# A change to a kernel

A Trainium2 kernel in Tile for eight cores. Each change is traced through the code before it is run; then its result is given, and at the end why.

## The inputs

From the reference program:

~~~python
D_MODEL = 1024
BATCH = 1
SEQ = 1024
DEPTH = 1
CHUNK = 64
D_MIX = D_MODEL
D_HGRN = D_MIX // 2
D_CONV = D_MIX - D_HGRN
HGRN_HEAD_DIM = 128
HGRN_HEADS = D_HGRN // HGRN_HEAD_DIM
CONV_WIDTH = 3
CONV_GROUPS = 8
EPS = 1e-6
IN_COLS = 4 * D_HGRN + 4 * D_CONV
kernel_name = "hgrn2_shortconv_parallel_hybrid"
_drawn_inputs = setup_float32
def setup_float32(seed: int = 0) -> dict:
    key = jax.random.key(0)
    ks = jax.random.split(key, 9)
    f32 = jnp.float32
    x = jax.random.normal(ks[0], (BATCH, SEQ, D_MODEL), f32)
    norm_gain = 1.0 + 0.02 * jax.random.normal(ks[1], (DEPTH, D_MODEL), f32)
    w_in = jax.random.normal(ks[2], (DEPTH, D_MODEL, IN_COLS), f32) * D_MODEL ** -0.5
    lb_logits = 1.0 + 0.1 * jax.random.normal(ks[3], (DEPTH + 1, D_HGRN), f32)
    conv_w = jax.random.normal(ks[4], (DEPTH, CONV_WIDTH, D_CONV), f32) * CONV_WIDTH ** -0.5
    hgrn_norm_gain = 1.0 + 0.02 * jax.random.normal(ks[5], (DEPTH, D_HGRN), f32)
    conv_norm_gain = 1.0 + 0.02 * jax.random.normal(ks[6], (DEPTH, D_CONV), f32)
    w_out = jax.random.normal(ks[7], (DEPTH, D_MIX, D_MODEL), f32) * D_MIX ** -0.5
    final_norm_gain = 1.0 + 0.02 * jax.random.normal(ks[8], (D_MODEL,), f32)
    return {"x": x, "norm_gain": norm_gain, "w_in": w_in, "lb_logits": lb_logits,
            "conv_w": conv_w, "hgrn_norm_gain": hgrn_norm_gain,
            "conv_norm_gain": conv_norm_gain, "w_out": w_out,
            "final_norm_gain": final_norm_gain}
def setup_float32(seed=0):
    import zlib
    import numpy as np
    out = dict(_drawn_inputs(seed))
    spreads = {}
    factors = {}
    for name, (base, spread) in spreads.items():
        noise = np.random.default_rng([zlib.crc32(name.encode()), seed]).standard_normal(out[name].shape)
        drawn = base * np.exp(spread * noise) if base else spread * noise
        out[name] = __import__('jax').numpy.asarray(drawn.astype(out[name].dtype))
    for name, factor in factors.items():
        out[name] = (out[name] * factor).astype(out[name].dtype)
    return out
def setup_inputs():
    return {k: jnp.asarray(v).astype(jnp.bfloat16) for k, v in setup_float32(0).items()}
~~~

## The kernel

This version passes the check below.

~~~python
import ml_dtypes
import numpy as np
import concourse.bass as bass
import concourse.tile as tile
from concourse import mybir
from concourse.kernels.custom_comms.operand import DstId, remote_transfer
from concourse.libnrt import (
    TRN2_NUM_CORES_PER_NODE,
    PhysicalAddress,
    get_dma_mask_from_physical,
    logical_to_physical_core_id,
)
NODE = TRN2_NUM_CORES_PER_NODE
FP = mybir.dt.float32
BF = mybir.dt.bfloat16
ACT = mybir.ActivationFunctionType
ALU = mybir.AluOpType
P = 128
T = 512
EPS = 1e-6
def input_shard_spec():
    heads = ("core_b", "hbm")
    return {
        "x": (None, "core_a", None),
        "lb_logits": (None, heads),
        "conv_w": (None, None, heads),
        "hgrn_norm_gain": (None, heads),
        "conv_norm_gain": (None, heads),
    }
def _peer(node, lg, rank):
    src = logical_to_physical_core_id(lg, node, trn_type="TRN2")
    dst = logical_to_physical_core_id(lg - lg % 8 + rank, node, trn_type="TRN2")
    pa = PhysicalAddress.from_phys(dst)
    return DstId(rid=pa.rid, pnc=pa.pnc), get_dma_mask_from_physical(src, dst)
def _pick(mask, taken, n):
    free = [e for e in range(16) if (mask & ~taken) >> e & 1][:n]
    assert len(free) == n
    return sum(1 << e for e in free)
def kernel(tc: tile.TileContext, ins: dict, outs: list) -> None:
    nc = tc.nc
    x = ins["x"][0]
    w_in = ins["w_in"][0]
    w_out = ins["w_out"][0]
    out = outs[0][0]
    eye = np.eye(P, dtype=np.float32)
    s = np.arange(P)
    tri = (s[:, None] <= s[None, :]).astype(np.float32)
    blk = (s[:, None] // 64 == s[None, :] // 64).astype(np.float32) / 64.0
    ctab = nc.inline_tensor(np.concatenate([eye, tri, blk], axis=1).astype(ml_dtypes.bfloat16), name="ctab")
    with (
        tc.sbuf_pool(name="sb", bufs=1) as sb,
        tc.psum_pool(name="ps", bufs=8) as ps,
    ):
        def bank(shape, dt=FP, name="bank"):
            return ps.tile(shape, dt, name=name, tag="bank")
        xt = []
        for m in range(4):
            xm = sb.tile([P, 1024], BF, name=f"x{m}")
            nc.sync.dma_start(out=xm[:], in_=x[m * P : (m + 1) * P, :])
            xt.append(xm)
        rows = sb.tile([16, P], BF, name="rows")
        cst = sb.tile([P, 384], BF, name="cst")
        nc.vector.memset(rows[:], 0.0)
        nc.scalar.dma_start(out=rows[0:8, :], in_=ins["norm_gain"][0].rearrange("(r c) -> r c", c=P))
        nc.scalar.dma_start(out=cst[:], in_=ctab[:, :])
        nc.scalar.dma_start(out=rows[10:12, :], in_=ins["lb_logits"][:, :])
        nc.gpsimd.dma_start(out=rows[8:9, :], in_=ins["hgrn_norm_gain"][:, :])
        nc.gpsimd.dma_start(out=rows[9:10, :], in_=ins["conv_norm_gain"][:, :])
        nc.gpsimd.dma_start(out=rows[12:15, :], in_=ins["conv_w"][0])
        ident = cst[:, 0:128]
        tri_m = cst[:, 128:256]
        blkones = cst[:, 256:384]
        pid = nc.sync.partition_id()
        h_s = pid % 4
        col = dict(q=0, f=1, i=2, za=3, u=4, b=5, c=6, zb=7)
        order = ["f", "i", "q", "u", "c", "b", "za", "zb"]
        w_v = w_in.rearrange("(k p) c -> p k c", p=P)
        W = {}
        for g in order:
            wg = sb.tile([P, 8, P], BF, name=f"w_{g}")
            nc.sync.dma_start(out=wg[:], in_=w_v[:, :, bass.ds(h_s * P + col[g] * 512, P)])
            W[g] = wg
        wo = sb.tile([P, 8, 1024], BF, name="wo")
        for q4 in range(2):
            nc.sync.dma_start(
                out=wo[:, 4 * q4 : 4 * q4 + 4, :],
                in_=w_out[512 * q4 : 512 * (q4 + 1), :].rearrange("(k p) d -> p k d", p=P),
            )
        xr = sb.tile([P, 1024], BF, name="xr")
        nc.sync.dma_start(out=xr[:], in_=x[bass.ds(h_s * P, P), :])
        fg = sb.tile([P, 1024], BF, name="fg")
        nc.sync.dma_start(out=fg[:], in_=ins["final_norm_gain"][None, :].to_broadcast([P, 1024]))
        xh = sb.tile([2, 1024], BF, name="xh")
        s_in = sb.tile([P, P], BF, name="s_in")
        mix_in = sb.tile([P, 4, 2, P], BF, name="mix_in")
        rowbuf = sb.tile([P, 8, 1024], BF, name="rowbuf")
        mix_a = sb.tile([P, T], BF, name="mix_a")
        mix_b = sb.tile([P, T], BF, name="mix_b")
        yo = sb.tile([P, 1024], BF, name="yo")
        coll = tc.collective(
            replica_groups=[list(range(8))],
            shared_outs=[xh[:], s_in[:], mix_in[:], rowbuf[:]],
            sems=11,
        )
        cc = coll.__enter__()
        sem_x, sem_s, sem_b, sem_a = cc.sems[:4]
        sem_o = [None] + list(cc.sems[4:])
        def arms():
            for arm in tc.SwitchCoreId([mybir.EngineType.Pool], n=4 * NODE):
                yield arm.node_id_4 & 1, arm.logical, arm.logical % 8
        zero = sb.tile([P, P], BF, name="zero")
        nc.gpsimd.memset(zero[:], 0.0)
        zrow = sb.tile([2, 1024], BF, name="zrow")
        nc.gpsimd.memset(zrow[:], 0.0)
        ones = sb.tile([P, P], BF, name="ones")
        nc.vector.memset(ones[:], 1.0 / P)
        nhalf = sb.tile([P, 1], FP, name="nhalf")
        nc.vector.memset(nhalf[:], -0.5)
        epst = sb.tile([P, 1], FP, name="epst")
        nc.vector.memset(epst[:], EPS)
        reset = sb.tile([P, 2, P], BF, name="reset")
        nc.vector.memset(reset[:], 1.0)
        nc.vector.memset(reset[:, :, 0:1], 0.0)
        sc = sb.tile([P, 4, P], BF, name="sc")
        nc.vector.memset(sc[:], 0.0)
        par = sb.tile([P, 16], FP, name="par")
        lbd = sb.tile([P, 4], FP, name="lbd")
        nfb = sb.tile([P, 1], FP, name="nfb")
        gain_a, gain_b = par[:, 8:9], par[:, 9:10]
        fa, fb = lbd[:, 2:3], lbd[:, 3:4]
        cw = par[:, 12:15]
        hT = sb.tile([P, 8, T], BF, name="hT")
        ss = sb.tile([P, 4], FP, name="ss")
        rs = sb.tile([P, 4], FP, name="rs")
        xn = [sb.tile([P, 1024], BF, name=f"xn{m}") for m in range(4)]
        junk = [sb.tile([P, 1024], BF, name=f"junk{m}") for m in range(4)]
        ms = tc.manual_schedule(engines={mybir.EngineType.Activation, mybir.EngineType.PE})
        ms.__enter__()
        nc.scalar.preload_act_table_set("silu_and_others")
        def stat(m):
            if m % 2 == 0:
                nc.scalar.activation(junk[m][:], xt[m][:], ACT.Square, accum_out=ss[:, m : m + 1])
            else:
                nc.vector.scalar_tensor_tensor(
                    junk[m][:], xt[m][:], 1.0, xt[m][:], ALU.mult, ALU.mult, accum_out=ss[:, m : m + 1])
            nc.vector.tensor_scalar(rs[:, m : m + 1], ss[:, m : m + 1], 1.0 / 1024, EPS, ALU.mult, ALU.add)
            nc.gpsimd.tensor_tensor(rs[:, m : m + 1], rs[:, m : m + 1], nhalf[:], ALU.pow)
            nc.vector.tensor_scalar(xn[m][:], xt[m][:], rs[:, m : m + 1], None, ALU.mult)
        def params():
            pp = bank([P, 16], BF)
            nc.tensor.transpose(pp[:], rows[:], cst[0:16, 0:16])
            nc.vector.tensor_copy(par[:], pp[:])
            nc.vector.tensor_sub(lbd[:, 0:1], par[:, 10:11], par[:, 11:12])
            nc.scalar.activation(lbd[:, 1:2], lbd[:, 0:1], ACT.Tanh, scale=0.5)
            nc.vector.tensor_scalar(lbd[:, 2:3], lbd[:, 1:2], 0.25, 0.75, ALU.mult, ALU.add)
            nc.vector.tensor_scalar(lbd[:, 3:4], lbd[:, 1:2], -0.25, 0.25, ALU.mult, ALU.add)
            nc.vector.tensor_scalar(nfb[:], fb, -1.0, None, ALU.mult)
        def trans(pair):
            for kq in range(2):
                tp = bank([P, 4, 256], BF)
                for k4 in range(4):
                    k = kq * 4 + k4
                    for mm in range(2):
                        nc.tensor.transpose(
                            tp[:, k4, mm * P : (mm + 1) * P], xn[pair * 2 + mm][:, k * P : (k + 1) * P], ident)
                for k4 in range(4):
                    k = kq * 4 + k4
                    dst = hT[:, k, pair * 256 : (pair + 1) * 256]
                    if k % 2 == 0:
                        nc.vector.tensor_scalar(dst, tp[:, k4, :], par[:, k : k + 1], None, ALU.mult)
                    else:
                        nc.scalar.activation(dst, tp[:, k4, :], ACT.Copy, scale=par[:, k : k + 1])
        def proj_k(acc, g, ks, rhs):
            for k in ks:
                nc.tensor.matmul(acc, W[g][:, k, :], rhs(k), start=(k == 0), stop=(k == 7))
        def full(k):
            return hT[:, k, :]
        def proj(g):
            acc = bank([P, T])
            proj_k(acc[:], g, range(8), full)
            return acc
        stat(0)
        stat(1)
        stat(2)
        stat(3)
        params()
        for node, lg, r in arms():
            dst, mask = _peer(node, lg, r ^ 4)
            cc.remote_dma_fused([remote_transfer(
                dst_ids=[dst], dma_engine_mask=_pick(mask, 0, 2), remote_sem=sem_x.sem,
                src=xn[3][126:128, :] if r < 4 else zrow[:], dst=xh[:])])
        cc.wait_inc(sem_x, 2, acquire=[xh[:]])
        f_ps = bank([P, T])
        th = sb.tile([P, T], FP, name="th")
        lf = sb.tile([P, T], FP, name="lf")
        kk = sb.tile([P, T], FP, name="kk")
        b = sb.tile([P, 4, P], FP, name="b")
        be = sb.tile([P, 4, P], FP, name="be")
        enb = sb.tile([P, T], FP, name="enb")
        eb = sb.tile([P, 4, P], FP, name="eb")
        kinv = sb.tile([P, T], BF, name="kinv")
        for hf in range(2):
            trans(hf)
            sl = slice(hf * 256, (hf + 1) * 256)
            for k in range(8):
                nc.tensor.matmul(f_ps[:, sl], W["f"][:, k, :], hT[:, k, sl], start=(k == 0), stop=(k == 7))
            nc.scalar.activation(th[:, sl], f_ps[:, sl], ACT.Tanh, scale=0.5)
        nc.scalar.preload_act_table_set("natural_log_exp_and_others")
        flat = lambda ap: ap.rearrange("p a c -> p (a c)")
        for hf in range(2):
            sl = slice(hf * 256, (hf + 1) * 256)
            s2 = slice(hf * 2, hf * 2 + 2)
            nc.scalar.activation(lf[:, sl], th[:, sl], ACT.Ln, bias=fa, scale=fb)
            nc.vector.tensor_scalar(kk[:, sl], th[:, sl], nfb[:], fb, ALU.mult, ALU.add)
            nc.vector.tensor_tensor_scan(flat(b[:, s2, :]), flat(reset[:]), lf[:, sl], 0.0, ALU.mult, ALU.add)
            nc.vector.tensor_tensor(be[:, s2, :], b[:, s2, :], b[:, s2, 63:64].to_broadcast([P, 2, P]), ALU.subtract)
        for hf in range(2):
            sl = slice(hf * 256, (hf + 1) * 256)
            s2 = slice(hf * 2, hf * 2 + 2)
            nc.scalar.activation(enb[:, sl], flat(be[:, s2, :]), ACT.Exp, scale=-1.0)
            nc.vector.tensor_mul(kinv[:, sl], kk[:, sl], enb[:, sl])
        nc.scalar.activation(flat(eb[:]), flat(be[:]), ACT.Exp)
        e63 = sb.tile([P, 4], FP, name="e63")
        nc.scalar.activation(e63[:], b[:, :, 63], ACT.Exp)
        G = sb.tile([P, 4], FP, name="G")
        nc.vector.tensor_mul(G[:, 0:3], eb[:, 0:3, 127], e63[:, 1:4])
        pf = sb.tile([P, 4], FP, name="pf")
        nc.vector.tensor_copy(pf[:, 0:1], e63[:, 0:1])
        for m in range(1, 4):
            nc.vector.tensor_mul(pf[:, m : m + 1], pf[:, m - 1 : m], G[:, m - 1 : m])
        v_ps = bank([P, 4, P])
        for m in range(4):
            for k in range(8):
                nc.tensor.matmul(v_ps[:, m, :], hT[:, k, m * P : (m + 1) * P], W["i"][:, k, :], start=(k == 0), stop=(k == 7))
        v = sb.tile([P, 4, P], BF, name="v")
        nc.scalar.copy(v[:], v_ps[:])
        q_ps = proj("q")
        kT_ps = bank([P, 4, P], BF)
        for m in range(4):
            nc.tensor.transpose(kT_ps[:, m, :], kinv[:, m * P : (m + 1) * P], ident)
        kT = sb.tile([P, 4, P], BF, name="kT")
        nc.vector.tensor_copy(kT[:], kT_ps[:])
        qd = sb.tile([P, 4, P], BF, name="qd")
        nc.vector.tensor_mul(flat(qd[:]), q_ps[:], flat(eb[:]))
        qf = sb.tile([P, 4, P], BF, name="qf")
        nc.gpsimd.tensor_tensor(qf[:], qd[:], pf[:].unsqueeze(2).to_broadcast([P, 4, P]), ALU.mult)
        u_p = bank([P, T])
        proj_k(u_p[:], "u", range(4), full)
        up = bank([P, 4, P])
        for m in range(4):
            nc.tensor.matmul(up[:, m, :], kT[:, m, :], v[:, m, :], start=True, stop=True)
        proj_k(u_p[:], "u", range(4, 8), full)
        X = [None]
        tcur = up[:, 0, :]
        for m in range(3):
            xm = sb.tile([P, P], BF, name=f"X{m + 1}")
            tn = sb.tile([P, P], FP, name=f"t{m + 1}")
            nc.vector.scalar_tensor_tensor(tn[:], tcur, G[:, m : m + 1], up[:, m + 1, :], ALU.mult, ALU.add) if m else None
            if m == 0:
                t0 = sb.tile([P, P], FP, name="t0")
                nc.vector.tensor_copy(t0[:], up[:, 0, :])
                tcur = t0[:]
                nc.vector.scalar_tensor_tensor(tn[:], tcur, G[:, 0:1], up[:, 1, :], ALU.mult, ALU.add)
            nc.gpsimd.tensor_scalar(xm[:], tcur, G[:, m : m + 1], None, ALU.mult)
            X.append(xm)
            tcur = tn[:]
        s_end = sb.tile([P, P], BF, name="s_end")
        nc.vector.tensor_scalar(s_end[:], tcur, eb[:, 3, 127:128], None, ALU.mult)
        for node, lg, r in arms():
            dst, mask = _peer(node, lg, r ^ 4)
            cc.remote_dma_fused([remote_transfer(
                dst_ids=[dst], dma_engine_mask=_pick(mask, 0, 8), remote_sem=sem_s.sem,
                src=s_end[:] if r < 4 else zero[:], dst=s_in[:])])
        cc.wait_inc(sem_s, 8, acquire=[s_in[:]])
        hh_ps = bank([P, 8, 2], BF)
        for k in range(8):
            nc.tensor.transpose(hh_ps[:, k, :], xh[0:2, k * P : (k + 1) * P], cst[0:2, 0:2])
        hh = sb.tile([P, 8, 2], BF, name="hh")
        nc.vector.tensor_tensor(hh[:], hh_ps[:], par[:, 0:8].unsqueeze(2).to_broadcast([P, 8, 2]), ALU.mult)
        hal = bank([P, 2, 2])
        us = sb.tile([P, T + 2], BF, name="us")
        nc.scalar.copy(us[:, 2:], u_p[:])
        sc_ps = bank([P, 4, P])
        for m in range(4):
            nc.tensor.matmul(sc_ps[0:64, m, :], kinv[:, m * P : m * P + 64], qd[:, m, :], start=True, stop=True)
            nc.tensor.matmul(sc_ps[64:128, m, 64:], kinv[:, m * P + 64 : (m + 1) * P], qd[:, m, 64:], start=True, stop=True)
        nc.vector.tensor_tensor(sc[0:64, :, :], sc_ps[0:64, :, :], tri_m[0:64, :].unsqueeze(1).to_broadcast([64, 4, P]), ALU.mult)
        nc.vector.tensor_tensor(
            sc[64:128, :, 64:], sc_ps[64:128, :, 64:], tri_m[64:128, 64:].unsqueeze(1).to_broadcast([64, 4, 64]), ALU.mult)
        c_p = proj("c")
        for gi, g in enumerate(("u", "c")):
            for k in range(8):
                nc.tensor.matmul(hal[:, gi, :], W[g][:, k, :], hh[:, k, :], start=(k == 0), stop=(k == 7))
        cu = sb.tile([P, T + 2], BF, name="cu")
        nc.vector.tensor_copy(us[:, 0:2], hal[:, 0, :])
        nc.vector.tensor_mul(cu[:, 0:2], hal[:, 1, :], us[:, 0:2])
        nc.vector.tensor_mul(cu[:, 2:], c_p[:], us[:, 2:])
        y1 = sb.tile([P, T], FP, name="y1")
        nc.vector.tensor_scalar(y1[:], cu[:, 0:T], cw[:, 0:1], None, ALU.mult)
        y2 = sb.tile([P, T], FP, name="y2")
        nc.vector.scalar_tensor_tensor(y2[:], cu[:, 1 : T + 1], cw[:, 1:2], y1[:], ALU.mult, ALU.add)
        y3 = sb.tile([P, T], FP, name="y3")
        nc.vector.scalar_tensor_tensor(y3[:], cu[:, 2 : T + 2], cw[:, 2:3], y2[:], ALU.mult, ALU.add)
        o_ps = bank([P, T])
        for m in range(4):
            nc.tensor.matmul(o_ps[:, m * P : (m + 1) * P], v[:, m, :], sc[:, m, :], start=(m == 0), stop=False, skip_group_check=True)
        for m in range(1, 4):
            nc.tensor.matmul(o_ps[:, m * P : (m + 1) * P], X[m][:], qd[:, m, :], start=False, stop=False, skip_group_check=True)
        b_p = proj("b")
        yb = sb.tile([P, T], BF, name="yb")
        nc.vector.tensor_mul(yb[:], b_p[:], y3[:])
        nc.tensor.matmul(o_ps[:], s_in[:], flat(qf[:]), start=False, stop=True, skip_group_check=True)
        sq_a = sb.tile([P, T], BF, name="sq_a")
        nc.scalar.activation(sq_a[:], o_ps[:], ACT.Square)
        sq_b = sb.tile([P, T], BF, name="sq_b")
        nc.scalar.activation(sq_b[:], yb[:], ACT.Square)
        za_p = bank([P, T])
        proj_k(za_p[:], "za", range(4), full)
        ms_a, ms_b = bank([P, T]), bank([P, T])
        nc.tensor.matmul(ms_a[:], ones[:], sq_a[:], start=True, stop=True)
        nc.tensor.matmul(ms_b[:], blkones, sq_b[:], start=True, stop=True)
        proj_k(za_p[:], "za", range(4, 8), full)
        rn = {}
        for nm, msx in (("a", ms_a), ("b", ms_b)):
            rn[nm] = sb.tile([P, T], FP, name=f"rn_{nm}")
            nc.scalar.activation(rn[nm][:], msx[:], ACT.Ln, bias=epst[:])
            nc.scalar.activation(rn[nm][:], rn[nm][:], ACT.Exp, scale=-0.5)
        on = sb.tile([P, T], BF, name="on")
        nc.vector.scalar_tensor_tensor(on[:], o_ps[:], gain_a, rn["a"][:], ALU.mult, ALU.mult)
        bn = sb.tile([P, T], BF, name="bn")
        nc.vector.scalar_tensor_tensor(bn[:], yb[:], gain_b, rn["b"][:], ALU.mult, ALU.mult)
        nc.scalar.preload_act_table_set("silu_and_others")
        def send_mix(src, ab, sem):
            for node, lg, r in arms():
                tr, taken = [], 0
                for j in range(4):
                    dst, mask = _peer(node, lg, (r & 4) + j)
                    m = _pick(mask, taken, 4)
                    taken |= m
                    tr.append(remote_transfer(
                        dst_ids=[dst], dma_engine_mask=m, remote_sem=sem.sem,
                        src=src[:, j * P : (j + 1) * P], dst=mix_in[:, r & 3, ab, :]))
                cc.remote_dma_fused(tr)
        sz_a = sb.tile([P, T], BF, name="sz_a")
        nc.scalar.activation(sz_a[:], za_p[:], ACT.Silu)
        nc.vector.tensor_mul(mix_a[:], on[:], sz_a[:])
        send_mix(mix_a, 0, sem_a)
        zb_p = proj("zb")
        sz_b = sb.tile([P, T], BF, name="sz_b")
        nc.scalar.activation(sz_b[:], zb_p[:], ACT.Silu)
        nc.vector.tensor_mul(mix_b[:], bn[:], sz_b[:])
        send_mix(mix_b, 1, sem_b)
        cc.wait_inc(sem_a, 16, acquire=[mix_in[:, :, 0, :]])
        cc.wait_inc(sem_b, 16, acquire=[mix_in[:, :, 1, :]])
        y = sb.tile([P, 1024], FP, name="y")
        yss = sb.tile([P, 4], FP, name="yss")
        yj = sb.tile([P, 1024], BF, name="yj")
        acc = [bank([P, 512]), bank([P, 512])]
        for n in range(2):
            sl = slice(n * 512, (n + 1) * 512)
            nc.tensor.matmul(acc[n][:], ident, xr[:, sl], start=True, stop=False)
            for h in range(4):
                nc.tensor.matmul(acc[n][:], mix_in[:, h, 0, :], wo[:, h, sl], start=False, stop=False)
        for n in range(2):
            sl = slice(n * 512, (n + 1) * 512)
            for h in range(4):
                nc.tensor.matmul(acc[n][:], mix_in[:, h, 1, :], wo[:, 4 + h, sl], start=False, stop=(h == 3))
            nc.scalar.activation(yj[:, sl], acc[n][:], ACT.Square, accum_out=yss[:, n : n + 1])
            nc.vector.tensor_tensor(y[:, sl], acc[n][:], fg[:, sl], ALU.mult)
        nc.vector.tensor_add(yss[:, 2:3], yss[:, 0:1], yss[:, 1:2])
        nc.vector.tensor_scalar(yss[:, 3:4], yss[:, 2:3], 1.0 / 1024, EPS, ALU.mult, ALU.add)
        nc.gpsimd.tensor_tensor(yss[:, 3:4], yss[:, 3:4], nhalf[:], ALU.pow)
        nc.vector.tensor_scalar(yo[:, 0:512], y[:, 0:512], yss[:, 3:4], None, ALU.mult)
        nc.scalar.activation(yo[:, 512:], y[:, 512:], ACT.Copy, scale=yss[:, 3:4])
        ms.__exit__(None, None, None)
        for node, lg, r in arms():
            if r == 0:
                for k in range(1, 8):
                    cc.wait_inc(sem_o[k], 16 if k < 4 else 8, acquire=[rowbuf[:, k, :]])
            else:
                dst, mask = _peer(node, lg, 0)
                n = 16 if r < 4 else 8
                cc.remote_dma_fused([remote_transfer(
                    dst_ids=[dst], dma_engine_mask=_pick(mask, 0, n), remote_sem=sem_o[r].sem, src=yo[:], dst=rowbuf[:, r, :])])
        coll.__exit__(None, None, None)
        nc.sync.dma_start(out=out[0:P, :], in_=yo[:], cond=(pid == 0))
        for k in (1, 2, 3, 4, 5, 6, 7):
            nc.sync.dma_start(out=out[k * P : (k + 1) * P, :], in_=rowbuf[:, k, :], cond=(pid == 0))
~~~

## The check

Each version is built for the chip and then run in the instruction-level simulator with its race detector on. The run must end, and the outputs must be finite and agree with the reference within bounds. A version can fail by a data race, a semaphore race, a deadlock, NaN or inf, wrong values, a read of memory that it has not written, or a refusal by the build. The simulator fills memory that was never written with NaN and refuses most reads of bytes that still belong to an earlier tile. Tile gives a tile its slot at its first write; tiles of one tag take their slots in the order in which the code first writes them, while other ready work may be reordered; a deadlock over slots is found when the kernel is built. The race detector takes semaphore waits and drains, with what follows from them, as order. Queue order serves between TensorE's matmuls and transposes, except in the row-tile case below; on another engine it does not order a compute instruction's write after an earlier compute instruction's read, whatever the distance. It also counts as data races, when nothing orders them, two engines on one PSUM bank and 32-partition quadrant, reads included; two matmuls from different row tiles of one tiling mode into one bank and quadrant; and two Pool instructions in which different Q7 cores both read or both write the same 16 partitions, the cores being counted from each operand's start partition. A wait on an engine's compute instruction covers its earlier compute instructions. Most reads of SBUF or PSUM bytes last written under another tensor's name are refused, padding included.

## Change 1, to the kernel above

~~~diff
--- before.py
+++ after.py
@@ -60,7 +60,9 @@
             xt.append(xm)
         rows = sb.tile([16, P], BF, name="rows")
         cst = sb.tile([P, 384], BF, name="cst")
+        warm = sb.tile([P, T], BF, name="warm")
         nc.vector.memset(rows[:], 0.0)
+        nc.vector.memset(warm[:], 0.0)
         nc.scalar.dma_start(out=rows[0:8, :], in_=ins["norm_gain"][0].rearrange("(r c) -> r c", c=P))
         nc.scalar.dma_start(out=cst[:], in_=ctab[:, :])
         nc.scalar.dma_start(out=rows[10:12, :], in_=ins["lb_logits"][:, :])
@@ -72,50 +74,52 @@
         blkones = cst[:, 256:384]
         pid = nc.sync.partition_id()
         h_s = pid % 4
+        n_s = pid % 2
+        tt_s = h_s // 2
         col = dict(q=0, f=1, i=2, za=3, u=4, b=5, c=6, zb=7)
-        order = ["f", "i", "q", "u", "c", "b", "za", "zb"]
+        order = ["f", "i", "u", "q", "c", "b", "za", "zb"]
         w_v = w_in.rearrange("(k p) c -> p k c", p=P)
         W = {}
         for g in order:
             wg = sb.tile([P, 8, P], BF, name=f"w_{g}")
             nc.sync.dma_start(out=wg[:], in_=w_v[:, :, bass.ds(h_s * P + col[g] * 512, P)])
             W[g] = wg
-        wo = sb.tile([P, 8, 1024], BF, name="wo")
+        wo = sb.tile([P, 8, 512], BF, name="wo")
+        wo_v = w_out.rearrange("(k p) d -> p k d", p=P)
         for q4 in range(2):
             nc.sync.dma_start(
-                out=wo[:, 4 * q4 : 4 * q4 + 4, :],
-                in_=w_out[512 * q4 : 512 * (q4 + 1), :].rearrange("(k p) d -> p k d", p=P),
-            )
-        xr = sb.tile([P, 1024], BF, name="xr")
-        nc.sync.dma_start(out=xr[:], in_=x[bass.ds(h_s * P, P), :])
-        fg = sb.tile([P, 1024], BF, name="fg")
-        nc.sync.dma_start(out=fg[:], in_=ins["final_norm_gain"][None, :].to_broadcast([P, 1024]))
-        xh = sb.tile([2, 1024], BF, name="xh")
+                out=wo[:, 4 * q4 : 4 * q4 + 4, :], in_=wo_v[:, 4 * q4 : 4 * q4 + 4, bass.ds(n_s * 512, 512)])
+        xr = sb.tile([P, 2, 512], BF, name="xr")
+        for hf in range(2):
+            nc.sync.dma_start(
+                out=xr[:, hf, :], in_=x[bass.ds(tt_s * P + hf * 256, P), bass.ds(n_s * 512, 512)])
+        fg = sb.tile([P, 512], BF, name="fg")
+        nc.sync.dma_start(
+            out=fg[:], in_=ins["final_norm_gain"][None, bass.ds(n_s * 512, 512)].to_broadcast([P, 512]))
+        hh = sb.tile([P, 8, 2], BF, name="hh")
         s_in = sb.tile([P, P], BF, name="s_in")
-        mix_in = sb.tile([P, 4, 2, P], BF, name="mix_in")
-        rowbuf = sb.tile([P, 8, 1024], BF, name="rowbuf")
-        mix_a = sb.tile([P, T], BF, name="mix_a")
-        mix_b = sb.tile([P, T], BF, name="mix_b")
-        yo = sb.tile([P, 1024], BF, name="yo")
+        mix_in = [sb.tile([P, 4, 2, P], BF, name=f"mix_in{i}") for i in range(2)]
+        ssr = [sb.tile([P, 1], FP, name=f"ssr{i}") for i in range(2)]
+        rb = [[sb.tile([P, 1024], BF, name=f"rb{i}_{j}") for j in range(4)] for i in range(2)]
         coll = tc.collective(
             replica_groups=[list(range(8))],
-            shared_outs=[xh[:], s_in[:], mix_in[:], rowbuf[:]],
-            sems=11,
+            shared_outs=[hh[:], s_in[:]] + [m[:] for m in mix_in] + [m[:] for m in ssr] + [m[:] for r_ in rb for m in r_],
+            sems=14,
         )
         cc = coll.__enter__()
-        sem_x, sem_s, sem_b, sem_a = cc.sems[:4]
-        sem_o = [None] + list(cc.sems[4:])
+        sem_x, sem_s = cc.sems[:2]
+        sem_m = cc.sems[2:4]
+        sem_r = cc.sems[4:6]
+        sem_o = [cc.sems[6:10], cc.sems[10:14]]
         def arms():
             for arm in tc.SwitchCoreId([mybir.EngineType.Pool], n=4 * NODE):
                 yield arm.node_id_4 & 1, arm.logical, arm.logical % 8
         zero = sb.tile([P, P], BF, name="zero")
         nc.gpsimd.memset(zero[:], 0.0)
-        zrow = sb.tile([2, 1024], BF, name="zrow")
-        nc.gpsimd.memset(zrow[:], 0.0)
         ones = sb.tile([P, P], BF, name="ones")
         nc.vector.memset(ones[:], 1.0 / P)
-        nhalf = sb.tile([P, 1], FP, name="nhalf")
-        nc.vector.memset(nhalf[:], -0.5)
+        nhalf = sb.tile([P, 256], FP, name="nhalf")
+        nc.gpsimd.memset(nhalf[:], -0.5)
         epst = sb.tile([P, 1], FP, name="epst")
         nc.vector.memset(epst[:], EPS)
         reset = sb.tile([P, 2, P], BF, name="reset")
@@ -130,67 +134,64 @@
         fa, fb = lbd[:, 2:3], lbd[:, 3:4]
         cw = par[:, 12:15]
         hT = sb.tile([P, 8, T], BF, name="hT")
-        ss = sb.tile([P, 4], FP, name="ss")
+        ss = sb.tile([P, 5], FP, name="ss")
         rs = sb.tile([P, 4], FP, name="rs")
-        xn = [sb.tile([P, 1024], BF, name=f"xn{m}") for m in range(4)]
+        diag = [sb.tile([P, P], BF, name=f"diag{m}") for m in range(4)]
         junk = [sb.tile([P, 1024], BF, name=f"junk{m}") for m in range(4)]
-        ms = tc.manual_schedule(engines={mybir.EngineType.Activation, mybir.EngineType.PE})
+        hx = sb.tile([P, 8, 2], BF, name="hx")
+        E = mybir.EngineType
+        ms = tc.manual_schedule(engines={E.Activation, E.PE, E.DVE})
         ms.__enter__()
         nc.scalar.preload_act_table_set("silu_and_others")
-        def stat(m):
-            if m % 2 == 0:
-                nc.scalar.activation(junk[m][:], xt[m][:], ACT.Square, accum_out=ss[:, m : m + 1])
+        wb = bank([P, T])
+        for _ in range(9):
+            nc.tensor.matmul(wb[:], warm[:, 0:P], warm[:], start=True, stop=True)
+        def sq_act(m, lo, hi, c):
+            nc.scalar.activation(junk[m][:, lo:hi], xt[m][:, lo:hi], ACT.Square, accum_out=ss[:, c : c + 1])
+        def sq_dve(m, lo, hi, c):
+            nc.vector.scalar_tensor_tensor(
+                junk[m][:, lo:hi], xt[m][:, lo:hi], 1.0, xt[m][:, lo:hi], ALU.mult, ALU.mult, accum_out=ss[:, c : c + 1])
+        def rstd(m):
+            c = ss[:, m : m + 1]
+            if m == 3:
+                nc.vector.tensor_scalar(c, c, ss[:, 4:5], 1024 * EPS, ALU.add, ALU.add)
             else:
-                nc.vector.scalar_tensor_tensor(
-                    junk[m][:], xt[m][:], 1.0, xt[m][:], ALU.mult, ALU.mult, accum_out=ss[:, m : m + 1])
-            nc.vector.tensor_scalar(rs[:, m : m + 1], ss[:, m : m + 1], 1.0 / 1024, EPS, ALU.mult, ALU.add)
-            nc.gpsimd.tensor_tensor(rs[:, m : m + 1], rs[:, m : m + 1], nhalf[:], ALU.pow)
-            nc.vector.tensor_scalar(xn[m][:], xt[m][:], rs[:, m : m + 1], None, ALU.mult)
-        def params():
-            pp = bank([P, 16], BF)
-            nc.tensor.transpose(pp[:], rows[:], cst[0:16, 0:16])
-            nc.vector.tensor_copy(par[:], pp[:])
-            nc.vector.tensor_sub(lbd[:, 0:1], par[:, 10:11], par[:, 11:12])
-            nc.scalar.activation(lbd[:, 1:2], lbd[:, 0:1], ACT.Tanh, scale=0.5)
-            nc.vector.tensor_scalar(lbd[:, 2:3], lbd[:, 1:2], 0.25, 0.75, ALU.mult, ALU.add)
-            nc.vector.tensor_scalar(lbd[:, 3:4], lbd[:, 1:2], -0.25, 0.25, ALU.mult, ALU.add)
-            nc.vector.tensor_scalar(nfb[:], fb, -1.0, None, ALU.mult)
+                nc.vector.tensor_scalar(c, c, 1024 * EPS, None, ALU.add)
+            nc.gpsimd.tensor_tensor(rs[:, m : m + 1], c, nhalf[:, 0:1], ALU.pow)
+        def mkdiag(m):
+            nc.vector.tensor_scalar(diag[m][:], ident, rs[:, m : m + 1], 32.0, ALU.mult, ALU.mult)
+        sq_act(0, 0, 1024, 0)
+        sq_dve(1, 0, 1024, 1)
+        rstd(0)
+        rstd(1)
+        sq_act(2, 0, 1024, 2)
+        pp = bank([P, 16], BF)
+        nc.tensor.transpose(pp[:], rows[:], cst[0:16, 0:16])
+        mkdiag(0)
+        nc.vector.tensor_copy(par[:], pp[:])
+        mkdiag(1)
+        rstd(2)
+        sq_dve(3, 512, 1024, 4)
+        sq_act(3, 0, 512, 3)
         def trans(pair):
-            for kq in range(2):
-                tp = bank([P, 4, 256], BF)
-                for k4 in range(4):
-                    k = kq * 4 + k4
-                    for mm in range(2):
-                        nc.tensor.transpose(
-                            tp[:, k4, mm * P : (mm + 1) * P], xn[pair * 2 + mm][:, k * P : (k + 1) * P], ident)
-                for k4 in range(4):
-                    k = kq * 4 + k4
-                    dst = hT[:, k, pair * 256 : (pair + 1) * 256]
-                    if k % 2 == 0:
-                        nc.vector.tensor_scalar(dst, tp[:, k4, :], par[:, k : k + 1], None, ALU.mult)
-                    else:
-                        nc.scalar.activation(dst, tp[:, k4, :], ACT.Copy, scale=par[:, k : k + 1])
-        def proj_k(acc, g, ks, rhs):
-            for k in ks:
-                nc.tensor.matmul(acc, W[g][:, k, :], rhs(k), start=(k == 0), stop=(k == 7))
-        def full(k):
-            return hT[:, k, :]
-        def proj(g):
-            acc = bank([P, T])
-            proj_k(acc[:], g, range(8), full)
-            return acc
-        stat(0)
-        stat(1)
-        stat(2)
-        stat(3)
-        params()
-        for node, lg, r in arms():
-            dst, mask = _peer(node, lg, r ^ 4)
-            cc.remote_dma_fused([remote_transfer(
-                dst_ids=[dst], dma_engine_mask=_pick(mask, 0, 2), remote_sem=sem_x.sem,
-                src=xn[3][126:128, :] if r < 4 else zrow[:], dst=xh[:])])
-        cc.wait_inc(sem_x, 2, acquire=[xh[:]])
-        f_ps = bank([P, T])
+            tp = [bank([P, 2, 256]) for _ in range(4)]
+            for mm in range(2):
+                m = pair * 2 + mm
+                for k in range(8):
+                    nc.tensor.matmul(
+                        tp[k // 2][:, k % 2, mm * P : (mm + 1) * P], xt[m][:, k * P : (k + 1) * P], diag[m][:],
+                        start=True, stop=True)
+            return tp
+        def evac_dve(pair, tp, j):
+            sl = slice(pair * 256, (pair + 1) * 256)
+            nc.vector.tensor_tensor(
+                hT[:, 2 * j : 2 * j + 2, sl], tp[j][:], par[:, 2 * j : 2 * j + 2].unsqueeze(2).to_broadcast([P, 2, 256]), ALU.mult)
+        def evac_act(pair, tp, j):
+            sl = slice(pair * 256, (pair + 1) * 256)
+            for i in range(2):
+                k = 2 * j + i
+                nc.scalar.activation(hT[:, k, sl], tp[j][:, i, :], ACT.Copy, scale=par[:, k : k + 1])
+        f_ps = None
         th = sb.tile([P, T], FP, name="th")
         lf = sb.tile([P, T], FP, name="lf")
         kk = sb.tile([P, T], FP, name="kk")
@@ -199,69 +200,101 @@
         enb = sb.tile([P, T], FP, name="enb")
         eb = sb.tile([P, 4, P], FP, name="eb")
         kinv = sb.tile([P, T], BF, name="kinv")
-        for hf in range(2):
-            trans(hf)
+        flat = lambda ap: ap.rearrange("p a c -> p (a c)")
+        tp0 = trans(0)
+        mkdiag(2)
+        evac_dve(0, tp0, 0)
+        evac_act(0, tp0, 2)
+        rstd(3)
+        evac_dve(0, tp0, 1)
+        evac_act(0, tp0, 3)
+        mkdiag(3)
+        tp1 = trans(1)
+        evac_dve(1, tp1, 0)
+        evac_act(1, tp1, 2)
+        evac_dve(1, tp1, 1)
+        evac_act(1, tp1, 3)
+        nc.vector.tensor_sub(lbd[:, 0:1], par[:, 10:11], par[:, 11:12])
+        nc.scalar.activation(lbd[:, 1:2], lbd[:, 0:1], ACT.Tanh, scale=0.5)
+        nc.vector.tensor_scalar(lbd[:, 2:3], lbd[:, 1:2], 0.25, 0.75, ALU.mult, ALU.add)
+        nc.vector.tensor_scalar(lbd[:, 3:4], lbd[:, 1:2], -0.25, 0.25, ALU.mult, ALU.add)
+        nc.vector.tensor_scalar(nfb[:], fb, -1.0, None, ALU.mult)
+        nc.vector.tensor_copy(hx[:], hT[:, :, 510:512])
+        for node, lg, r in arms():
+            dst, mask = _peer(node, lg, r ^ 4)
+            cc.remote_dma_fused([remote_transfer(
+                dst_ids=[dst], dma_engine_mask=_pick(mask, 0, 4), remote_sem=sem_x.sem,
+                src=flat(hx[:]) if r < 4 else zero[:, 0:16], dst=flat(hh[:]))])
+        cc.wait_inc(sem_x, 4, acquire=[hh[:]])
+        f_ps = bank([P, T])
+        korder = [0, 1, 4, 5, 2, 3, 6, 7]
+        for hf in range(2):
             sl = slice(hf * 256, (hf + 1) * 256)
-            for k in range(8):
+            for k in korder:
                 nc.tensor.matmul(f_ps[:, sl], W["f"][:, k, :], hT[:, k, sl], start=(k == 0), stop=(k == 7))
             nc.scalar.activation(th[:, sl], f_ps[:, sl], ACT.Tanh, scale=0.5)
         nc.scalar.preload_act_table_set("natural_log_exp_and_others")
-        flat = lambda ap: ap.rearrange("p a c -> p (a c)")
-        for hf in range(2):
-            sl = slice(hf * 256, (hf + 1) * 256)
-            s2 = slice(hf * 2, hf * 2 + 2)
+        def proj_k(acc, g, ks, rhs):
+            for k in ks:
+                nc.tensor.matmul(acc, W[g][:, k, :], rhs(k), start=(k == 0), stop=(k == 7))
+        def full(k):
+            return hT[:, k, :]
+        halves = [(slice(h * 256, (h + 1) * 256), slice(2 * h, 2 * h + 2)) for h in range(2)]
+        for sl, s2 in halves:
             nc.scalar.activation(lf[:, sl], th[:, sl], ACT.Ln, bias=fa, scale=fb)
             nc.vector.tensor_scalar(kk[:, sl], th[:, sl], nfb[:], fb, ALU.mult, ALU.add)
+        v_ps = bank([P, 4, P])
+        for m in range(4):
+            for k in range(8):
+                nc.tensor.matmul(v_ps[:, m, :], hT[:, k, m * P : (m + 1) * P], W["i"][:, k, :], start=(k == 0), stop=(k == 7))
+        u_p = bank([P, T])
+        proj_k(u_p[:], "u", range(8), full)
+        for sl, s2 in halves:
             nc.vector.tensor_tensor_scan(flat(b[:, s2, :]), flat(reset[:]), lf[:, sl], 0.0, ALU.mult, ALU.add)
             nc.vector.tensor_tensor(be[:, s2, :], b[:, s2, :], b[:, s2, 63:64].to_broadcast([P, 2, P]), ALU.subtract)
-        for hf in range(2):
-            sl = slice(hf * 256, (hf + 1) * 256)
-            s2 = slice(hf * 2, hf * 2 + 2)
+        for sl, s2 in halves:
             nc.scalar.activation(enb[:, sl], flat(be[:, s2, :]), ACT.Exp, scale=-1.0)
             nc.vector.tensor_mul(kinv[:, sl], kk[:, sl], enb[:, sl])
         nc.scalar.activation(flat(eb[:]), flat(be[:]), ACT.Exp)
         e63 = sb.tile([P, 4], FP, name="e63")
         nc.scalar.activation(e63[:], b[:, :, 63], ACT.Exp)
+        nc.scalar.preload_act_table_set("silu_and_others")
+        v = sb.tile([P, 4, P], BF, name="v")
+        nc.scalar.copy(v[:], v_ps[:])
+        q_ps = bank([P, T])
+        proj_k(q_ps[:], "q", range(4), full)
+        kT_ps = bank([P, 4, P], BF)
+        for m in range(4):
+            nc.tensor.transpose(kT_ps[:, m, :], kinv[:, m * P : (m + 1) * P], ident)
+        proj_k(q_ps[:], "q", range(4, 8), full)
+        kT = sb.tile([P, 4, P], BF, name="kT")
+        nc.scalar.copy(kT[:], kT_ps[:])
+        us = sb.tile([P, T + 2], BF, name="us")
+        nc.scalar.copy(us[:, 2:], u_p[:])
         G = sb.tile([P, 4], FP, name="G")
         nc.vector.tensor_mul(G[:, 0:3], eb[:, 0:3, 127], e63[:, 1:4])
         pf = sb.tile([P, 4], FP, name="pf")
         nc.vector.tensor_copy(pf[:, 0:1], e63[:, 0:1])
         for m in range(1, 4):
             nc.vector.tensor_mul(pf[:, m : m + 1], pf[:, m - 1 : m], G[:, m - 1 : m])
-        v_ps = bank([P, 4, P])
-        for m in range(4):
-            for k in range(8):
-                nc.tensor.matmul(v_ps[:, m, :], hT[:, k, m * P : (m + 1) * P], W["i"][:, k, :], start=(k == 0), stop=(k == 7))
-        v = sb.tile([P, 4, P], BF, name="v")
-        nc.scalar.copy(v[:], v_ps[:])
-        q_ps = proj("q")
-        kT_ps = bank([P, 4, P], BF)
-        for m in range(4):
-            nc.tensor.transpose(kT_ps[:, m, :], kinv[:, m * P : (m + 1) * P], ident)
-        kT = sb.tile([P, 4, P], BF, name="kT")
-        nc.vector.tensor_copy(kT[:], kT_ps[:])
         qd = sb.tile([P, 4, P], BF, name="qd")
         nc.vector.tensor_mul(flat(qd[:]), q_ps[:], flat(eb[:]))
         qf = sb.tile([P, 4, P], BF, name="qf")
         nc.gpsimd.tensor_tensor(qf[:], qd[:], pf[:].unsqueeze(2).to_broadcast([P, 4, P]), ALU.mult)
-        u_p = bank([P, T])
-        proj_k(u_p[:], "u", range(4), full)
         up = bank([P, 4, P])
         for m in range(4):
             nc.tensor.matmul(up[:, m, :], kT[:, m, :], v[:, m, :], start=True, stop=True)
-        proj_k(u_p[:], "u", range(4, 8), full)
+        c_p = bank([P, T])
+        proj_k(c_p[:], "c", range(4), full)
         X = [None]
-        tcur = up[:, 0, :]
+        t0 = sb.tile([P, P], FP, name="t0")
+        nc.vector.tensor_copy(t0[:], up[:, 0, :])
+        tcur = t0[:]
         for m in range(3):
             xm = sb.tile([P, P], BF, name=f"X{m + 1}")
             tn = sb.tile([P, P], FP, name=f"t{m + 1}")
-            nc.vector.scalar_tensor_tensor(tn[:], tcur, G[:, m : m + 1], up[:, m + 1, :], ALU.mult, ALU.add) if m else None
-            if m == 0:
-                t0 = sb.tile([P, P], FP, name="t0")
-                nc.vector.tensor_copy(t0[:], up[:, 0, :])
-                tcur = t0[:]
-                nc.vector.scalar_tensor_tensor(tn[:], tcur, G[:, 0:1], up[:, 1, :], ALU.mult, ALU.add)
-            nc.gpsimd.tensor_scalar(xm[:], tcur, G[:, m : m + 1], None, ALU.mult)
+            nc.vector.scalar_tensor_tensor(tn[:], tcur, G[:, m : m + 1], up[:, m + 1, :], ALU.mult, ALU.add)
+            nc.scalar.activation(xm[:], tcur, ACT.Copy, scale=G[:, m : m + 1])
             X.append(xm)
             tcur = tn[:]
         s_end = sb.tile([P, P], BF, name="s_end")
@@ -272,14 +305,6 @@
                 dst_ids=[dst], dma_engine_mask=_pick(mask, 0, 8), remote_sem=sem_s.sem,
                 src=s_end[:] if r < 4 else zero[:], dst=s_in[:])])
         cc.wait_inc(sem_s, 8, acquire=[s_in[:]])
-        hh_ps = bank([P, 8, 2], BF)
-        for k in range(8):
-            nc.tensor.transpose(hh_ps[:, k, :], xh[0:2, k * P : (k + 1) * P], cst[0:2, 0:2])
-        hh = sb.tile([P, 8, 2], BF, name="hh")
-        nc.vector.tensor_tensor(hh[:], hh_ps[:], par[:, 0:8].unsqueeze(2).to_broadcast([P, 8, 2]), ALU.mult)
-        hal = bank([P, 2, 2])
-        us = sb.tile([P, T + 2], BF, name="us")
-        nc.scalar.copy(us[:, 2:], u_p[:])
         sc_ps = bank([P, 4, P])
         for m in range(4):
             nc.tensor.matmul(sc_ps[0:64, m, :], kinv[:, m * P : m * P + 64], qd[:, m, :], start=True, stop=True)
@@ -287,50 +312,68 @@
         nc.vector.tensor_tensor(sc[0:64, :, :], sc_ps[0:64, :, :], tri_m[0:64, :].unsqueeze(1).to_broadcast([64, 4, P]), ALU.mult)
         nc.vector.tensor_tensor(
             sc[64:128, :, 64:], sc_ps[64:128, :, 64:], tri_m[64:128, 64:].unsqueeze(1).to_broadcast([64, 4, 64]), ALU.mult)
-        c_p = proj("c")
+        proj_k(c_p[:], "c", range(4, 8), full)
+        hal = bank([P, 2, 2])
         for gi, g in enumerate(("u", "c")):
             for k in range(8):
                 nc.tensor.matmul(hal[:, gi, :], W[g][:, k, :], hh[:, k, :], start=(k == 0), stop=(k == 7))
         cu = sb.tile([P, T + 2], BF, name="cu")
+        nc.vector.tensor_mul(cu[:, 2:], c_p[:], us[:, 2:])
         nc.vector.tensor_copy(us[:, 0:2], hal[:, 0, :])
         nc.vector.tensor_mul(cu[:, 0:2], hal[:, 1, :], us[:, 0:2])
-        nc.vector.tensor_mul(cu[:, 2:], c_p[:], us[:, 2:])
         y1 = sb.tile([P, T], FP, name="y1")
         nc.vector.tensor_scalar(y1[:], cu[:, 0:T], cw[:, 0:1], None, ALU.mult)
         y2 = sb.tile([P, T], FP, name="y2")
         nc.vector.scalar_tensor_tensor(y2[:], cu[:, 1 : T + 1], cw[:, 1:2], y1[:], ALU.mult, ALU.add)
         y3 = sb.tile([P, T], FP, name="y3")
         nc.vector.scalar_tensor_tensor(y3[:], cu[:, 2 : T + 2], cw[:, 2:3], y2[:], ALU.mult, ALU.add)
+        b_p = bank([P, T])
+        proj_k(b_p[:], "b", range(4), full)
         o_ps = bank([P, T])
         for m in range(4):
             nc.tensor.matmul(o_ps[:, m * P : (m + 1) * P], v[:, m, :], sc[:, m, :], start=(m == 0), stop=False, skip_group_check=True)
         for m in range(1, 4):
             nc.tensor.matmul(o_ps[:, m * P : (m + 1) * P], X[m][:], qd[:, m, :], start=False, stop=False, skip_group_check=True)
-        b_p = proj("b")
+        proj_k(b_p[:], "b", range(4, 8), full)
+        nc.tensor.matmul(o_ps[:], s_in[:], flat(qf[:]), start=False, stop=True, skip_group_check=True)
         yb = sb.tile([P, T], BF, name="yb")
         nc.vector.tensor_mul(yb[:], b_p[:], y3[:])
-        nc.tensor.matmul(o_ps[:], s_in[:], flat(qf[:]), start=False, stop=True, skip_group_check=True)
         sq_a = sb.tile([P, T], BF, name="sq_a")
         nc.scalar.activation(sq_a[:], o_ps[:], ACT.Square)
         sq_b = sb.tile([P, T], BF, name="sq_b")
         nc.scalar.activation(sq_b[:], yb[:], ACT.Square)
-        za_p = bank([P, T])
-        proj_k(za_p[:], "za", range(4), full)
-        ms_a, ms_b = bank([P, T]), bank([P, T])
-        nc.tensor.matmul(ms_a[:], ones[:], sq_a[:], start=True, stop=True)
-        nc.tensor.matmul(ms_b[:], blkones, sq_b[:], start=True, stop=True)
-        proj_k(za_p[:], "za", range(4, 8), full)
-        rn = {}
-        for nm, msx in (("a", ms_a), ("b", ms_b)):
-            rn[nm] = sb.tile([P, T], FP, name=f"rn_{nm}")
-            nc.scalar.activation(rn[nm][:], msx[:], ACT.Ln, bias=epst[:])
-            nc.scalar.activation(rn[nm][:], rn[nm][:], ACT.Exp, scale=-0.5)
-        on = sb.tile([P, T], BF, name="on")
-        nc.vector.scalar_tensor_tensor(on[:], o_ps[:], gain_a, rn["a"][:], ALU.mult, ALU.mult)
-        bn = sb.tile([P, T], BF, name="bn")
-        nc.vector.scalar_tensor_tensor(bn[:], yb[:], gain_b, rn["b"][:], ALU.mult, ALU.mult)
-        nc.scalar.preload_act_table_set("silu_and_others")
-        def send_mix(src, ab, sem):
+        z_p = [bank([P, 2, 256]) for _ in range(2)]
+        def proj_z(hf, ab):
+            for k in range(8):
+                nc.tensor.matmul(
+                    z_p[hf][:, ab, :], W["zb" if ab else "za"][:, k, :], hT[:, k, hf * 256 : (hf + 1) * 256],
+                    start=(k == 0), stop=(k == 7))
+        ms_p = [bank([P, T]) for _ in range(2)]
+        proj_z(0, 0)
+        nc.tensor.matmul(ms_p[0][:], ones[:], sq_a[:], start=True, stop=True)
+        nc.tensor.matmul(ms_p[1][:], blkones, sq_b[:], start=True, stop=True)
+        proj_z(0, 1)
+        proj_z(1, 0)
+        proj_z(1, 1)
+        rn = [sb.tile([P, T], FP, name=f"rn{ab}") for ab in range(2)]
+        on = [sb.tile([P, T], BF, name=f"on{ab}") for ab in range(2)]
+        sz = [sb.tile([P, 2, 256], BF, name=f"sz{h}") for h in range(2)]
+        mix = [sb.tile([P, 2, 2, P], BF, name=f"mix{h}") for h in range(2)]
+        for ab in range(2):
+            nc.scalar.activation(rn[ab][:], ms_p[ab][:], ACT.Identity, bias=epst[:])
+        for hf in range(2):
+            sl = slice(hf * 256, (hf + 1) * 256)
+            for ab in range(2):
+                nc.gpsimd.tensor_tensor(rn[ab][:, sl], rn[ab][:, sl], nhalf[:], ALU.pow)
+            nc.scalar.activation(flat(sz[hf][:]), flat(z_p[hf][:]), ACT.Silu)
+            for ab in range(2):
+                src = (yb if ab else o_ps)[:, sl]
+                nc.vector.scalar_tensor_tensor(on[ab][:, sl], src, gain_b if ab else gain_a, rn[ab][:, sl], ALU.mult, ALU.mult)
+                nc.vector.tensor_tensor(
+                    mix[hf][:, :, ab, :], on[ab][:, sl].rearrange("p (t c) -> p t c", t=2),
+                    sz[hf][:, ab, :].rearrange("p (t c) -> p t c", t=2), ALU.mult)
+        nc.scalar.preload_act_table_set("natural_log_exp_and_others")
+        for hf in range(2):
             for node, lg, r in arms():
                 tr, taken = [], 0
                 for j in range(4):
@@ -338,51 +381,50 @@
                     m = _pick(mask, taken, 4)
                     taken |= m
                     tr.append(remote_transfer(
-                        dst_ids=[dst], dma_engine_mask=m, remote_sem=sem.sem,
-                        src=src[:, j * P : (j + 1) * P], dst=mix_in[:, r & 3, ab, :]))
+                        dst_ids=[dst], dma_engine_mask=m, remote_sem=sem_m[hf].sem,
+                        src=flat(mix[hf][:, j >> 1, :, :]), dst=flat(mix_in[hf][:, r & 3, :, :])))
                 cc.remote_dma_fused(tr)
-        sz_a = sb.tile([P, T], BF, name="sz_a")
-        nc.scalar.activation(sz_a[:], za_p[:], ACT.Silu)
-        nc.vector.tensor_mul(mix_a[:], on[:], sz_a[:])
-        send_mix(mix_a, 0, sem_a)
-        zb_p = proj("zb")
-        sz_b = sb.tile([P, T], BF, name="sz_b")
-        nc.scalar.activation(sz_b[:], zb_p[:], ACT.Silu)
-        nc.vector.tensor_mul(mix_b[:], bn[:], sz_b[:])
-        send_mix(mix_b, 1, sem_b)
-        cc.wait_inc(sem_a, 16, acquire=[mix_in[:, :, 0, :]])
-        cc.wait_inc(sem_b, 16, acquire=[mix_in[:, :, 1, :]])
-        y = sb.tile([P, 1024], FP, name="y")
-        yss = sb.tile([P, 4], FP, name="yss")
-        yj = sb.tile([P, 1024], BF, name="yj")
-        acc = [bank([P, 512]), bank([P, 512])]
-        for n in range(2):
-            sl = slice(n * 512, (n + 1) * 512)
-            nc.tensor.matmul(acc[n][:], ident, xr[:, sl], start=True, stop=False)
-            for h in range(4):
-                nc.tensor.matmul(acc[n][:], mix_in[:, h, 0, :], wo[:, h, sl], start=False, stop=False)
-        for n in range(2):
-            sl = slice(n * 512, (n + 1) * 512)
-            for h in range(4):
-                nc.tensor.matmul(acc[n][:], mix_in[:, h, 1, :], wo[:, 4 + h, sl], start=False, stop=(h == 3))
-            nc.scalar.activation(yj[:, sl], acc[n][:], ACT.Square, accum_out=yss[:, n : n + 1])
-            nc.vector.tensor_tensor(y[:, sl], acc[n][:], fg[:, sl], ALU.mult)
-        nc.vector.tensor_add(yss[:, 2:3], yss[:, 0:1], yss[:, 1:2])
-        nc.vector.tensor_scalar(yss[:, 3:4], yss[:, 2:3], 1.0 / 1024, EPS, ALU.mult, ALU.add)
-        nc.gpsimd.tensor_tensor(yss[:, 3:4], yss[:, 3:4], nhalf[:], ALU.pow)
-        nc.vector.tensor_scalar(yo[:, 0:512], y[:, 0:512], yss[:, 3:4], None, ALU.mult)
-        nc.scalar.activation(yo[:, 512:], y[:, 512:], ACT.Copy, scale=yss[:, 3:4])
-        ms.__exit__(None, None, None)
-        for node, lg, r in arms():
-            if r == 0:
-                for k in range(1, 8):
-                    cc.wait_inc(sem_o[k], 16 if k < 4 else 8, acquire=[rowbuf[:, k, :]])
-            else:
+            cc.wait_inc(sem_m[hf], 16, acquire=[mix_in[hf][:]])
+        own = [sb.tile([P, 2], FP, name=f"own{h}") for h in range(2)]
+        fin = [sb.tile([P, 2], FP, name=f"fin{h}") for h in range(2)]
+        y = [sb.tile([P, 512], FP, name=f"y{h}") for h in range(2)]
+        yo = [sb.tile([P, 512], BF, name=f"yo{h}") for h in range(2)]
+        yj = sb.tile([P, 512], BF, name="yj")
+        acc = [bank([P, 512]) for _ in range(2)]
+        for hf in range(2):
+            nc.tensor.matmul(acc[hf][:], ident, xr[:, hf, :], start=True, stop=False)
+        for hf in range(2):
+            for ab in range(2):
+                for h in range(4):
+                    nc.tensor.matmul(acc[hf][:], mix_in[hf][:, h, ab, :], wo[:, 4 * ab + h, :], start=False, stop=(ab == 1 and h == 3))
+        for hf in range(2):
+            nc.scalar.activation(yj[:], acc[hf][:], ACT.Square, accum_out=own[hf][:, 0:1])
+            for node, lg, r in arms():
+                dst, mask = _peer(node, lg, r ^ 1)
+                cc.remote_dma_fused([remote_transfer(
+                    dst_ids=[dst], dma_engine_mask=_pick(mask, 0, 4), remote_sem=sem_r[hf].sem,
+                    src=own[hf][:, 0:1], dst=ssr[hf][:])])
+            cc.wait_inc(sem_r[hf], 4, acquire=[ssr[hf][:]])
+            nc.vector.tensor_scalar(own[hf][:, 1:2], own[hf][:, 0:1], 1.0 / 1024, EPS, ALU.mult, ALU.add)
+            nc.vector.tensor_tensor(y[hf][:], acc[hf][:], fg[:], ALU.mult)
+        for hf in range(2):
+            nc.scalar.activation(fin[hf][:, 0:1], ssr[hf][:], ACT.Ln, scale=1.0 / 1024, bias=own[hf][:, 1:2])
+            nc.scalar.activation(fin[hf][:, 1:2], fin[hf][:, 0:1], ACT.Exp, scale=-0.5)
+            nc.vector.tensor_scalar(yo[hf][:, 0:288], y[hf][:, 0:288], fin[hf][:, 1:2], None, ALU.mult)
+            nc.scalar.activation(yo[hf][:, 288:], y[hf][:, 288:], ACT.Copy, scale=fin[hf][:, 1:2])
+            for node, lg, r in arms():
                 dst, mask = _peer(node, lg, 0)
                 n = 16 if r < 4 else 8
+                j = (r >> 2) * 2 + ((r & 3) >> 1)
+                if r == 0:
+                    for k in range(4):
+                        cc.wait_inc(sem_o[hf][k], 32 if k < 2 else 16, acquire=[rb[hf][k][:]])
                 cc.remote_dma_fused([remote_transfer(
-                    dst_ids=[dst], dma_engine_mask=_pick(mask, 0, n), remote_sem=sem_o[r].sem, src=yo[:], dst=rowbuf[:, r, :])])
+                    dst_ids=[dst], dma_engine_mask=_pick(mask, 0, n), remote_sem=sem_o[hf][j].sem,
+                    src=yo[hf][:], dst=rb[hf][j][:, (r & 1) * 512 : (r & 1) * 512 + 512])])
+        ms.__exit__(None, None, None)
         coll.__exit__(None, None, None)
-        nc.sync.dma_start(out=out[0:P, :], in_=yo[:], cond=(pid == 0))
-        for k in (1, 2, 3, 4, 5, 6, 7):
-            nc.sync.dma_start(out=out[k * P : (k + 1) * P, :], in_=rowbuf[:, k, :], cond=(pid == 0))
+        for hf in range(2):
+            for j in range(4):
+                row = (j >> 1) * 512 + hf * 256 + (j & 1) * 128
+                nc.sync.dma_start(out=out[row : row + P, :], in_=rb[hf][j][:], cond=(pid == 0))
~~~

### Trace

1. Hunks in order.
   - `warm` [P,512] and its memset are added.
   - `n_s`, `tt_s` are added; `wo`, `xr`, `fg` shrink to a 512-column half; `order` swaps u and q.
   - The shared tiles become `hh`, `s_in`, `mix_in[2]`, `ssr[2]`, `rb[2][4]`; sems go from 11 to 14; `nhalf` widens to [P,256].
   - Normalisation becomes a matmul against `diag[m]`; DVE joins the manual schedule; nine warm matmuls go into `wb`.
   - The halo is now `hx` sent into `hh`; `korder` permutes the f projection; v and u move earlier.
   - `X` moves to ScalarE; the `xh` transposes go; c and b are split around other PE work.
   - z is split into `z_p[2]`; `rn` uses Pool pow; `mix` goes out in two halves on `sem_m`.
   - The output half-norm is exchanged over `sem_r`; the final rows gather into `rb` on `sem_o[hf][j]`.

2. Does every added tile have a writer first? `warm` is memset before the warm matmuls. `ss` columns 0 to 4 come from the four squares plus the `sq_dve(3, 512, 1024, 4)` half. `rstd(3)` adds column 4 after both. `rs` is (ss+1024·EPS)^-0.5, and `mkdiag` multiplies by 32, which equals (ss/1024+EPS)^-0.5. The scaling agrees with the old code.

3. Could the fixed DVE, PE and ACT orders wait in a ring? DVE runs rstd(0), rstd(1), mkdiag(0), the `par` copy, mkdiag(1). PE reaches the `pp` transpose after only the warm matmuls, so the copy is fed. trans(0) needs diag 0 and 1, both already placed. mkdiag(2) and mkdiag(3) precede trans(1) and need only squares and Pool pow. ACT issues its squares before its evacuations. No ring here.

4. PSUM tag `bank`, eight slots: `wb`, `pp` and four `tp0` fill six. `tp1` takes the last two and then the slots of `wb` and `pp`, whose readers are finished or independent of `tp1`. `f_ps` and its successors take the `tp` slots as evacuations end. Near the end `o_ps`, `z_p[0]`, `ms_p[0]`, `ms_p[1]`, `z_p[1]` are five live tiles, with `b_p` freed by `yb`, and `acc[0]` and `acc[1]` make at most seven. The slots suffice. `evac_dve` reads tp[0] and tp[1], `evac_act` reads tp[2] and tp[3], so those engines do not meet in one bank.

5. Do accumulation flags survive? `korder = [0, 1, 4, 5, 2, 3, 6, 7]` still begins at k=0 and ends at k=7. For `tp`, each 128-column piece is one matmul with start and stop. The PSUM page of the Trainium skill says `first_mm` clears bits and not data, so finished neighbours keep their values. In `o_ps` only m=0 starts; the last m=3 piece finds its bits clear and overwrites, then X[1..3] and `s_in` add. c and b being split at k=4 uses other banks between the halves, so their bits stay.

6. Halo: ranks below 4 send `hx`, hT columns 510:512, to rank r+4; ranks 4 and up send zeros back. Each transfer takes four engines and the wait is 4. `hx` already carries gain and norm, so dropping the `par` multiply on `hh` is consistent.

7. Do the mix indices agree? For hf=0, j=0 and 1 receive token tile 0, j=2 and 3 receive tile 1, matching `tt_s = h_s // 2` and `xr` rows `tt_s * P + hf * 256`. For hf=1 the rows start at 256. Four senders times four engines give 16, the value waited for. All four sends, including one to itself where j equals r&3, are issued before `cc.wait_inc(sem_m[hf], 16, ...)`, so a self-increment is available there.

8. Pool pow on `rn`: the operands are SBUF fp32 [P,256], all starting at partition 0, so each Q7 core keeps its own partitions. `nhalf` is written by Pool in the same layout. GpSimd never takes a PSUM operand here, because `ms_p` first goes through an ACT Identity.

9. Square sums: `own[hf][:, 0:1]` goes to r^1, the core with the same token tile and the other column half. Four engines meet a wait of 4. `fin` takes Ln(ssr/1024 + own/1024 + EPS) and then Exp(-0.5·). The send reads column 0 while DVE writes column 1: disjoint bytes. Send precedes wait, as in step 7.

10. Final gather: `j = (r >> 2) * 2 + ((r & 3) >> 1)` with `n = 16 if r < 4 else 8`. Who raises `sem_o[0][0]`? r=0 gives j=0 and n=16; r=1 gives j=0 and n=16. Total 32. `sem_o[0][1]` gets r=2 and r=3, 32. j=2 gets ranks 4 and 5, 16; j=3 gets ranks 6 and 7, 16. The waits `32 if k < 2 else 16` match these totals only with rank 0's own 16 counted.

11. When does rank 0 issue its own 16? In the arm for r == 0 the printed order is: `for k in range(4): cc.wait_inc(sem_o[hf][k], 32 if k < 2 else 16, acquire=[rb[hf][k][:]])`, and only after this `cc.remote_dma_fused(...)` with `remote_sem=sem_o[hf][j].sem`, j=0, destination rank 0. For hf=0, k=0, rank 1 brings the semaphore to 16. The other 16 come from the transfer placed behind the wait.

12. Can something else run that transfer? The arms are `SwitchCoreId([mybir.EngineType.Pool], ...)`, so wait and trigger both belong to rank 0's Pool stream. The DMA page of the Trainium skill says that DMA engines do not wait on semaphores; the issuing sequencer does, before dispatch. A trigger behind a blocked wait is therefore never dispatched. Could reordering lift the send ahead? The wait acquires `rb[hf][0]`, and the send writes into that very tile, so the tracked access gives it no freedom to move up. The old rank-0 arm had only waits and no self-send, so its waits depended only on peers.

13. Could another rank add the missing 16? Ranks 2 to 7 have j of 1, 2 or 3, and hf=1 uses `sem_o[1]`. None touches `sem_o[0][0]`. The value stays at 16 against 32. The output rows `(j >> 1) * 512 + hf * 256 + (j & 1) * 128` cover 0 to 1023 correctly, but those DMAs come after the stuck arm.

14. Weighing: norm, halo, PSUM and mix exchange close. The rank-0 self-wait is met on every schedule and lies after nothing found to fail earlier. The forecast is that rank 0's Pool stops at the first `sem_o[0][0]` wait and the run does not end.

Verdict before the run: it deadlocks (chance of passing: 5 in 100).

### Result

The version passed the check.

## Why change 1 passed

A near version was refused by the build:

~~~text
AssertionError: tensor_scalar on nc.gpsimd: op0=add and op1=pow must each be one of bypass, add, subtract, mult, max, min, is_equal, is_gt, is_ge, is_le, is_lt, the Pool engine's TENSOR_SCALAR op set (neuron-cc: NCC_IXCG966 "Instruction engine check failed (Pool)"; a bit-vector op pair is a Vector-engine-only form there, NCC_IBIR766). not_equal and the bit-vector ops run on nc.vector.tensor_scalar; divide, pow, mod and abs_max on neither engine's tensor_scalar
~~~

From that version to this one:

~~~diff
--- before.py
+++ after.py
@@ -153,13 +153,17 @@
                 junk[m][:, lo:hi], xt[m][:, lo:hi], 1.0, xt[m][:, lo:hi], ALU.mult, ALU.mult, accum_out=ss[:, c : c + 1])
         def rstd(m):
-            nc.gpsimd.tensor_scalar(rs[:, m : m + 1], ss[:, m : m + 1], 1024 * EPS, -0.5, ALU.add, ALU.pow)
+            c = ss[:, m : m + 1]
+            if m == 3:
+                nc.vector.tensor_scalar(c, c, ss[:, 4:5], 1024 * EPS, ALU.add, ALU.add)
+            else:
+                nc.vector.tensor_scalar(c, c, 1024 * EPS, None, ALU.add)
+            nc.gpsimd.tensor_tensor(rs[:, m : m + 1], c, nhalf[:, 0:1], ALU.pow)
         def mkdiag(m):
             nc.vector.tensor_scalar(diag[m][:], ident, rs[:, m : m + 1], 32.0, ALU.mult, ALU.mult)
         sq_act(0, 0, 1024, 0)
+        sq_dve(1, 0, 1024, 1)
         rstd(0)
-        sq_dve(1, 0, 1024, 1)
         rstd(1)
         sq_act(2, 0, 1024, 2)
-        rstd(2)
         pp = bank([P, 16], BF)
         nc.tensor.transpose(pp[:], rows[:], cst[0:16, 0:16])
@@ -167,4 +171,5 @@
         nc.vector.tensor_copy(par[:], pp[:])
         mkdiag(1)
+        rstd(2)
         sq_dve(3, 512, 1024, 4)
         sq_act(3, 0, 512, 3)
@@ -201,5 +206,4 @@
         evac_dve(0, tp0, 0)
         evac_act(0, tp0, 2)
-        nc.vector.tensor_tensor(ss[:, 3:4], ss[:, 3:4], ss[:, 4:5], ALU.add)
         rstd(3)
         evac_dve(0, tp0, 1)
~~~

The place most likely to break on the build side is `rstd`, which needs an add and a power. The near version did both in one Pool instruction, `nc.gpsimd.tensor_scalar(rs[:, m : m + 1], ss[:, m : m + 1], 1024 * EPS, -0.5, ALU.add, ALU.pow)`, and the message names that pair, `op0=add and op1=pow`: add is in the Pool set it lists, while pow is allowed on neither engine's `tensor_scalar`. This version adds on VectorE, for m=3 together with `ss[:, 4:5]`, and raises the power with `nc.gpsimd.tensor_tensor(rs[:, m : m + 1], c, nhalf[:, 0:1], ALU.pow)`, the form the original kernel already used. That rule comes from the message.

The place that looks like a deadlock is rank 0's `cc.wait_inc(sem_o[hf][k], 32 if k < 2 else 16, acquire=[rb[hf][k][:]])` ahead of its own send. By the settled tool fact, a default `wait_inc` only declares a count and holds no engine; later reads and writes on this core of the acquired buffer wait. Rank 0's send reads `yo[hf]` and goes out, so 16 + 16 reaches 32. Only the output DMAs, which read `rb`, and the end of the kernel, where every announced count is waited for, depend on it.

On a chip. No chip run of this version is shown, and a pass in the simulator leaves that open.

The trace in hindsight. Step 11 gives the printed order and the counts correctly; step 12 went wrong. It took `cc.wait_inc(sem_o[hf][k], 32 if k < 2 else 16, acquire=[rb[hf][k][:]])` for an instruction that blocks Pool, and treated the self-send's remote destination as a local write held by the acquire. Neither was checked. The call carries no `block_collective=True`, and the passing kernel already declares counts well before the work that depends on them. Step 13's 16 against 32 therefore falls: rank 0's own send supplies the rest, so the totals of step 10 hold. Step 13's stuck arm and step 14's forecast that Pool stops at the first `sem_o[0][0]` wait fall with it. The skill page's line about the issuing sequencer applies only to a wait that is executed.

Step 7's and step 9's reliance on the send standing before the wait was unneeded for the same reason. Step 2 checked the arithmetic of `rstd` but not whether its operations are legal, the one point where the near version failed. Step 8 checked pow on Pool for `rn` by memory and partitions only.

To carry over. When a declared remote count precedes a core's own contributing send, check whether the wait executes at all (here only with `block_collective=True`) before calling it a deadlock. When an add and a power move to Pool, check each operation against that instruction's permitted set.
